# Two-layer hybrid encoder with attention, gated recurrence and product-key experts

A Trainium2 kernel in Tile, and a series of changes to it. Each change is traced through the code, then its result is given.

The kernel builds a list of jobs for two layers and traces them in order; a job with `src` loads a weight block, splits it into high and low fp32r parts and multiplies it with the activations on TensorE, and its `post` drains the PSUM bank one turn later. Attention, the recurrence `lru` and the top-k selection are Python generators that the main loop steps between jobs, paced by estimated engine time, with `lru_until`, `drained` and `drain` forcing them forward where a buffer is reused. The large tiles `mixA`, `mixB0`, `mixG`, `GA`, `GB0` and others take turns in the one-slot tags `gA`, `gB0`, `gB1` and `gB2`. Tile derives the semaphores and slot waits from the order in which reads and writes are traced, so correctness rests on that order.

## The inputs

The reference program's inputs, by name, type and shape:

~~~text
x: float32 [1, 256, 1024]
c: float32 [1, 1024]
w_ada: float32 [2, 1024, 6144]
b_ada: float32 [2, 6144]
w_in: float32 [2, 1024, 8960]
b_gate: float32 [2, 4096]
a_sink: float32 [2, 8]
b_rpb: float32 [2, 8, 15, 31]
c_lambda: float32 [2, 4, 64]
c_norm_g: float32 [2, 512]
d_conv_w: float32 [2, 4, 512]
d_conv_b: float32 [2, 512]
d_wa: float32 [2, 2, 8, 64, 64]
d_ba: float32 [2, 2, 512]
d_wx: float32 [2, 2, 8, 64, 64]
d_bx: float32 [2, 2, 512]
d_lam: float32 [2, 2, 512]
w_branch: float32 [2, 4, 512, 1024]
w_out: float32 [2, 1024, 1024]
ln_g: float32 [2, 2, 1024]
ln_b: float32 [2, 2, 1024]
p_wq: float32 [2, 1024, 2048]
p_subkeys: float32 [2, 8, 2, 128, 128]
p_u: float32 [2, 16384, 1024]
p_v: float32 [2, 16384, 1024]
~~~

## The kernel

This version passes the check below. Parts that the changes do not touch are left out, as marked.

~~~python
import math
from collections import deque
from contextlib import ExitStack
from itertools import cycle
import numpy as np
import concourse.bass as bass
import concourse.tile as tile
from concourse import mybir
F32 = mybir.dt.float32
F32R = mybir.dt.float32r
BF = mybir.dt.bfloat16
F16 = mybir.dt.float16
I32 = mybir.dt.int32
U32 = mybir.dt.uint32
AF = mybir.ActivationFunctionType
OP = mybir.AluOpType
AX = mybir.AxisListType.X
DEPTH, T, D = 2, 256, 1024
NC8 = 8
ALPHA = (2.0 * DEPTH) ** 0.25
EPS = 1e-5
NEG = -1e30
NAREA = 3
NCAND = 4 * 16 + 12 * 4
LATE = 320 + DEPTH * 384
NB = 4
VLAST = 3
GSCALE = 4096.0
P_BADA, P_BG, P_LNG, P_LNB = 0, 96, 160, 192
P_NG, P_CW, P_CB, P_BA, P_BX, P_LAM = 224, 232, 264, 272, 288, 304
NPRM = 320
C_ID, C_IOTA, C_COS, C_SIN, C_MASK = 0, 128, 256, 512, 768
NCST = 1216
AQ, AK, AV, BQ, BK, BV, CQ, CK, CV, DX, DG, GATE = 0, 4, 5, 6, 10, 14, 18, 22, 26, 30, 34, 38
ADA = [n for m in range(8) for n in (8 + m, m)] + list(range(16, 48))
class Background:
    def __init__(self, width):
        self.active, self.pending = [None] * width, deque()
    def add(self, make):
        self.pending.append(make)
    def step(self, lane):
        if self.active[lane] is None:
            if not self.pending:
                return None
            self.active[lane] = self.pending.popleft()(lane)
        try:
            return next(self.active[lane])
        except StopIteration:
            self.active[lane] = None
            return 0.0
    def round(self):
        return any([self.step(i) is not None for i in range(len(self.active))])
    def run(self, budget):
        while budget > 0:
            c = self.step(0)
            if c is None:
                return 0.0
            budget -= c
        return -budget
class InOrder:
    def __init__(self, tc, engine):
        self.tc, self.engine = tc, engine
    def __getattr__(self, name):
        f = getattr(self.engine, name)
        return lambda *a, **k: self.tc.keep_in_program_order(f(*a, **k))
class Job:
    def __init__(self, src=None, mm=None, post=None, func=None, pre=None):
        self.src, self.mm, self.post, self.func, self.pre = src, mm, post, func, pre
        self.ready, self.hooks, self.area, self.split = False, [], False, None
def hybrid_encoder(tc, A, stop=None, dump=None):
    nc = tc.nc
    es = ExitStack()
    with es:
        pass
        pp = es.enter_context(tc.tile_pool(name="persist", bufs=1))
        big = es.enter_context(tc.tile_pool(name="big", bufs=1))
        hp = es.enter_context(tc.tile_pool(name="hp", bufs=1))
        st = es.enter_context(tc.tile_pool(name="stream", bufs=2))
        wk = es.enter_context(tc.tile_pool(name="work", bufs=2))
        dr = es.enter_context(tc.tile_pool(name="dram", bufs=1, space=bass.MemoryType.DRAM))
        ps = es.enter_context(tc.tile_pool(name="psum", bufs=1, space=bass.MemoryType.PSUM))
        _body(tc, nc, A, pp, big, hp, st, wk, ps, dr, stop, dump)
def _body(tc, nc, A, pp, big, hp, st, wk, ps, dr, stop, dump):
    V, S, PE = nc.vector, nc.scalar, nc.tensor
    VB, SB = InOrder(tc, V), InOrder(tc, S)
    def bank(k, shape, dt=F32, name="bk"):
        return ps.tile(shape, dt, name=f"{name}{k}", tag=f"k{k}")
    prm = pp.tile([128, NPRM], F32, name="prm")
    nc.sync.dma_start(prm, A["prm"])
    xd = dr.tile([128, NC8, T], F32, name="xd")
    mods = [pp.tile([128, 48], F32, name=f"mods{l}") for l in range(DEPTH)]
    sink = pp.tile([128, 16], F32, name="sink")
    lam = pp.tile([128, DEPTH], F32, name="lamv")
    cst = pp.tile([128, C_MASK], F32, name="cst")
    ident, iota = (cst[:, o:o + 128] for o in (C_ID, C_IOTA))
    cos, sin = cst[:, C_COS:C_COS + T], cst[:, C_SIN:C_SIN + T]
    mska = pp.tile([128, 2, 128], BF, name="mska")
    mskb = pp.tile([128, 64], BF, name="mskb")
    idbf = pp.tile([128, 128], BF, name="idbf")
    iota16 = pp.tile([128, 128], F16, name="iota16")
    ones = pp.tile([128, 1], F32, name="ones")
    sp2 = pp.tile([128, 16], F32, name="sp2")
    spn = pp.tile([128, 16], F32, name="spn")
    hba = pp.tile([128, 32], F32, name="hba")
    hbg = pp.tile([128, 64], F32, name="hbg")
    fold = pp.tile([128, 2, 2, NC8], F32, name="fold")
    opsc = pp.tile([128, NC8], F32, name="opsc")
    state = {"left": [], "leaving": []}
    def make_cact(parts=(0, 1)):
        if 0 in parts:
            state["cact"] = wk.tile([128, D], F32, name="cact", tag="cx", bufs=1)
            S.dma_start(state["cact"], bass.AP(tensor=A["c"].tensor, offset=A["c"].offset, ap=[[0, 128], [1, D]]))
        if 1 in parts:
            for k in range(2):
                c = state["cact"][:, k * 512:(k + 1) * 512]
                th = wk.tile([128, 512], F32, name="silu", tag=f"e{k}", bufs=1)
# ... lines 117 to 120 left out
    def late_setup():
# ... lines 122 to 139 left out
        s4 = wk.tile([128, DEPTH, 2], F32, name="lams", tag="tiny")
        V.tensor_reduce(s4.rearrange("p l a -> p (l a)"), d2, AX, OP.add)
        e4 = wk.tile([128, DEPTH, 2], F32, name="lame", tag="tiny")
# ... lines 143 to 147 left out
        w = wk.tile([128, 6, 16], F32, name="sp", tag="tiny")
# ... lines 149 to 164 left out
    def drain():
        drain_small()
        drain_small()
        while any([b.round() for b in bgs.values()]):
            pass
    def drained(b):
        while b.round():
            pass
    def drain_small():
        for make in state["left"]:
            bgs["small"].add(make)
        state["left"], state["leaving"] = state["leaving"], []
        drained(bgs["small"])
    def split_hi(hi, src, scale=1.0):
        return S.activation(hi, src, AF.Copy, scale=scale)
    def split_lo(lo, src, hi):
        return V.tensor_tensor(lo, src, hi.bitcast(F32), op=OP.subtract)
    def prod(out, whi, wlo, xhi, xlo, n, start=True, stop=True):
        for c in range(n):
            PE.matmul(out, wlo(c), xhi(c), start=start and c == 0, stop=False)
            PE.matmul(out, whi(c), xlo(c), start=False, stop=False)
            PE.matmul(out, whi(c), xhi(c), start=False, stop=stop and c == n - 1)
# ... lines 187 to 192 left out
    def ada_sum(l, i, buf, ks=(0, 1)):
        for k in ks:
            n = ADA[2 * i + k]
            V.tensor_tensor_reduce(out=buf[:, k], in0=buf[:, k], in1=state["cact"], scale=1.0,
                                   scalar=prm[:, P_BADA + 48 * l + n:P_BADA + 48 * l + n + 1],
                                   op0=OP.mult, op1=OP.add, accum_out=mods[l][:, n:n + 1])
    def mains(ks):
        state["banks"] = cycle(ks)
    def main_bank(shape, name):
        return bank(next(state["banks"]), shape, name=name)
    def new_chunks(name):
        return big.tile([128, 8, T], F32, name=name, tag="gB2")
    def new_areas(tag, more=0):
        state["areas"] = big.tile([128, NAREA, 2, NC8, 128], F32R, name="areas", tag="gB0")
        state["raws"] = big.tile([128, NAREA * D + more], F32, name="raws", tag=tag)
    def area_load(i, j):
        nc.sync.dma_start(state["raws"][:, i * D:(i + 1) * D], j.src)
    def area_split(i, j):
        raw = state["raws"][:, i * D:(i + 1) * D].rearrange("p (c m) -> p c m", c=NC8)
        j.split = state["areas"][:, i, 0], state["areas"][:, i, 1]
        split_hi(j.split[0], raw)
        split_lo(j.split[1], raw, j.split[0])
    def behind(*ins):
        es = ExitStack()
        for i in ins:
            es.enter_context(tc.issue_after(i.ins))
        return es
    def new_h():
        hi = hp.tile([128, NC8, T], F32R, name="hhi", tag="hhi")
        lo = hp.tile([128, NC8, T], F32R, name="hlo", tag="hlo")
        return hi, lo
    def stats(r, m, direct):
        if m == 0:
            state["ss"] = wk.tile([128, 2, T], F32, name="lnss", tag="pts", bufs=2)
# ... lines 227 to 230 left out
        sq = wk.tile([128, T], F32, name="sq", tag="t1k", bufs=5)
# ... lines 232 to 238 left out
    def rsqrt(y, hv):
        w = wk.tile([128, 2, 2], F32, name="newton", tag="newton")
# ... lines 241 to 245 left out
    def bcast_col(out, col):
        PE.transpose(out, col.to_broadcast([128, 128]), ident)
    def norm(r, emit):
# ... lines 249 to 252 left out
        stp = bank(7, [128, 2, 2], name="lnst")
        for i, xs in enumerate((state["rs"], [state["ss"][:, 1]])):
            for k, x in enumerate(xs):
                for t in range(2):
                    PE.matmul(stp[:, i, t:t + 1], x[:, t * 128:(t + 1) * 128], ones, start=i == k == t == 0, stop=k == len(xs) - 1,
                              skip_group_check=True)
        w = wk.tile([128, 4, 2], F32, name="lnw", tag="lnw")
        V.tensor_scalar(w[:, 0], stp[:, 0], -1.0 / D, None, op0=OP.mult)
        V.tensor_scalar(w[:, 1], stp[:, 1], 1.0 / D, EPS, op0=OP.mult, op1=OP.add)
        for t in range(2):
            V.scalar_tensor_tensor(w[:, 2, t:t + 1], w[:, 0, t:t + 1], w[:, 0, t:t + 1], w[:, 1, t:t + 1], op0=OP.mult, op1=OP.subtract)
        V.tensor_scalar(w[:, 3], w[:, 2], -0.5, EPS / 2, op0=OP.mult, op1=OP.max)
        rs = wk.tile([128, 2, 2], F32, name="rs", tag="rs")
        rsqrt(rs[:, 0], w[:, 3])
# ... lines 267 to 272 left out
        for ms in ((0,), (1, 2), (3, 4), (5, 6), (7,)):
            for i, op in enumerate((OP.mult, OP.add)):
                for m in ms:
                    V.tensor_tensor(r[:, m], r[:, m], b[i], op=op)
            for m in ms:
                emit(m)
    def norm_to_h(r, hi, lo, sc, sh, g, b):
# ... lines 280 to 286 left out
        def emit(m):
            h = wk.tile([128, T], F32, name="hf", tag="t1k", bufs=5)
# ... lines 289 to 293 left out
            S.activation(r[:, m], r[:, m], AF.Identity, scale=fold[:, 1, 0, m:m + 1], bias=fold[:, 1, 1, m:m + 1])
        S.dma_start(xd, r)
        state["behind"] = (marks["hi"], marks["lo"])
    jobs = []
    begin_areas = []
    def areas_of(js, before, n):
        for i, j in enumerate(js[:NAREA]):
            j.area = True
            before[n].hooks.append(lambda i=i, j=j: area_load(i, j))
            before[n + 1 + i].hooks.append(lambda i=i, j=j: area_split(i, j))
    def start_chunk(m):
        ada_sum(0, m, state["ada"][:, m])
        if m == 0:
            state["h"] = new_h()
        hi, lo = state["h"]
        x = state["x"][:, m]
        V.tensor_scalar(opsc[:, m:m + 1], mods[0][:, 8 + m:9 + m], 1.0, None, op0=OP.add)
        h = wk.tile([128, T], F32, name="hf", tag="t1k", bufs=5)
        S.activation(h, x, AF.Identity, scale=opsc[:, m:m + 1], bias=mods[0][:, m:m + 1])
        split_hi(hi[:, m], h)
        split_lo(lo[:, m], h, hi[:, m])
    def start_x():
# ... lines 316 to 319 left out
        state["ada"] = big.tile([128, 8, 2, D], F32, name="ada0", tag="gA")
        for m in range(NC8):
            ada_load(0, m, state["ada"][:, m])
            if m % 2 == 1 and m // 2 < NAREA:
                j = begin_areas[0][m // 2]
                area_load(m // 2, j)
                area_split(m // 2, j)
        load(NAREA + NRAW)
    def start_end():
        x = state["x"]
        S.activation(x, x, AF.Copy, scale=ALPHA)
        S.dma_start(xd, x)
    def layer(l):
        pv = lambda o, w=1: prm[:, o:o + w]
        def mix_begin():
            m = big.tile([128, 64, T], F32, name="mixA", tag="gA")
            state["m"] = m
            state["bh"] = [big.tile([128, 24, T], F32R, name="mixB0", tag="gB0"), None]
            state["gt"] = big.tile([128, 32, T], F32, name="mixG", tag="gB1")
            mains((0, 1, 5))
            state["ab"] = []
            state["scans"] = 0
            mf = m.rearrange("p a b -> p (a b)")
            state["wblk"] = big.tile([128, 16, 128], F32, name="wblk", tag="gB2")
# ... lines 344 to 347 left out
            load_bias()
        def w_in_job(n, post):
            def mm(hi, lo):
                out = main_bank([128, T], name="main")
                state["out"] = out
                xh, xl = state["h"]
                prod(out, lambda c: hi[:, c], lambda c: lo[:, c], lambda c: xh[:, c], lambda c: xl[:, c], NC8)
                return out
            return Job(src=A["w_in"][l, n], mm=mm, post=post)
        def rope_post(n, slot, scale):
            def post(out):
                dst = state["m"][:, slot]
                rot = wk.tile([128, T], F32, name="ropet", tag="t1k", bufs=5)
                S.activation(dst, out, AF.Copy, scale=scale)
                for a, b in ((0, 32), (32, 0), (64, 96), (96, 64)):
                    nc.sync.dma_start(rot[a:a + 32], dst[b:b + 32])
                def gen(lane):
                    yield 0.0
                    V.tensor_tensor(dst, dst, cos, op=OP.mult)
                    V.tensor_tensor(rot, rot, sin, op=OP.mult)
                    V.tensor_tensor(dst, dst, rot, op=OP.add)
                state["leaving"].append(gen)
            return post
        def copy_post(slot, scale=1.0):
            def post(out):
                S.activation(state["m"][:, slot], out, AF.Copy, scale=scale)
            return post
        def v_post(dst):
            def post(out):
                raw = wk.tile([128, T], F32, name="vx", tag="t1k", bufs=5)
                S.activation(raw, out, AF.Copy)
                def gen(lane):
                    yield 0.0
                    p = bank(2, [128, 2, 128], name="vt")
                    for t in range(2):
                        PE.transpose(p[:, t], raw[:, t * 128:(t + 1) * 128], ident)
                    V.tensor_copy(dst(), p)
                state["leaving"].append(gen)
            return post
        def vdst(slot, n, k):
            def f():
                v = state["m"][:, slot:slot + n].rearrange("p a b -> p (a b)").rearrange("p (t e) -> p t e", t=2)
                return v[:, :, k * 128:(k + 1) * 128]
            return f
        def vtok(slot, n):
            return state["m"][:, slot:slot + n].rearrange("p a b -> p (a b)").rearrange("p (t e) -> p t e", t=2)
        def bchunk(a, k):
            k = 16 * a + k
            return state["bh"][0][:, k] if k < 24 else state["bh"][1][:, k - 24]
        def bsplit(src, k):
            split_hi(bchunk(0, k), src)
            split_lo(bchunk(1, k), src, bchunk(0, k))
# ... lines 400 to 406 left out
        def e_tile(lane, g):
            if lane == 0:
                return wk.tile([128, 2, T], F32, name="e", tag=f"e{g}", bufs=1)
            return wk.tile([128, 2, T], F32, name="e", tag="pts", bufs=2)
        def pair(lane, branch, c):
# ... lines 412 to 427 left out
            for g, h in enumerate(heads):
                w = wk.tile([128, 5, 2], F32, name="aw", tag=f"aw{g}", bufs=2)
# ... lines 430 to 436 left out
                else:
                    for t in range(2):
                        V.tensor_tensor_reduce(out=e[:, t], in0=s[g][:, t], in1=state["bias"][:, t, h], scale=1.0, scalar=-3e38,
                                               op0=OP.add, op1=OP.max, accum_out=w[:, 0, t:t + 1])
                    V.tensor_scalar(w[:, 1], w[:, 0], -1.0, None, op0=OP.mult)
                    for t in range(2):
# ... lines 443 to 458 left out
            for kc in range(2):
                for g, h in enumerate(heads):
                    v = vtok(21, 1)[:, kc, 64 * g:64 * g + 64] if branch == 0 else vtok(22, 4)[:, kc, 64 * h:64 * h + 64]
                    PE.matmul(o[64 * g:64 * g + 64], v, es[g][:, kc], start=kc == 0, stop=kc == 1)
            bsplit(o, 4 * branch + c)
            state["ab"].append(c)
        def pairs(branch):
            def gen(lane):
                for c in range(4):
                    yield from pair(lane, branch, c)
            return gen
# ... lines 470 to 474 left out
        def head_c(lane, c):
            m = state["m"]
            e = []
            w = wk.tile([128, 2, 5, 2], F32, name="cw", tag="cw", bufs=2)
            s = [bank(3 + g, [128, 2, T], name="s") for g in range(2)]
            q, k = m[:, 13 + c], m[:, 17 + c]
            for t in range(2):
                for g in range(2):
                    p = slice(64 * g, 64 * g + 64)
                    PE.matmul(s[g][:, t], q[p, t * 128:(t + 1) * 128], k[p], start=True, stop=True)
            for g in range(2):
                V.tensor_reduce(w[:, g, 0], s[g], AX, OP.max)
                V.tensor_scalar(w[:, g, 1], w[:, g, 0], -1.0, None, op0=OP.mult)
                e.append(e_tile(c % 2, g))
                for t in range(2):
                    S.activation(e[g][:, t], s[g][:, t], AF.Exp, bias=w[:, g, 1, t:t + 1], accum_out=w[:, g, 2, t:t + 1])
            yield 2.9, 1.6
            V.reciprocal(w[:, :, 4], w[:, :, 2])
            V.tensor_scalar(w[:, 1, 4], w[:, 1, 4], lam[:, l:l + 1], -1.0, op0=OP.mult, op1=OP.mult)
            for t in range(2):
                V.tensor_scalar(e[1][:, t], e[1][:, t], w[:, 1, 4, t:t + 1], None, op0=OP.mult)
                V.scalar_tensor_tensor(e[0][:, t], e[0][:, t], w[:, 0, 4, t:t + 1], e[1][:, t], op0=OP.mult, op1=OP.add)
            yield 0.0, 1.9
            yield 0.0, 0.0
            pts = to_keys(e[0], 0)
            def tail(lane):
                yield 0.0, 0.0
                o = bank(6 + c % 2, [128, T], name="oc")
                for kc in range(2):
                    PE.matmul(o, vtok(26, 4)[:, kc, 128 * c:128 * c + 128], pts[:, kc], start=kc == 0, stop=kc == 1)
                od = m[:, 13 + c]
                S.activation(od, o, AF.Copy)
                sq = wk.tile([128, T], F32, name="sqc", tag="t1k", bufs=5)
                S.activation(sq, o, AF.Square)
                yield 0.8, 0.0
                stc = bank(2, [128, 2], name="stc")
                for t in range(2):
                    PE.matmul(stc[:, t:t + 1], sq[:, t * 128:(t + 1) * 128], ones, start=True, stop=True)
                ms = wk.tile([128, 2, 2], F32, name="msc", tag="cms", bufs=2)
                V.tensor_scalar(ms[:, 0], stc, 0.5 / 128, EPS / 2, op0=OP.mult, op1=OP.add)
                rsqrt(ms[:, 1], ms[:, 0])
                yield 0.0, 1.0
                yield 0.0, 0.0
                rb = bank(2, [128, T], name="rbc")
                for t in range(2):
                    bcast_col(rb[:, t * 128:(t + 1) * 128], ms[:, 1, t:t + 1])
                ng = wk.tile([128, 1], F32, name="ngc", tag="cng", bufs=2)
                V.tensor_scalar(ng, pv(P_NG + 4 * l + c), 1.0 - (0.8 - 0.6 * math.exp(-0.3 * l)), None, op0=OP.mult)
                V.scalar_tensor_tensor(od, od, ng, rb, op0=OP.mult, op1=OP.mult)
                bsplit(od, 8 + c)
            bgs["tail"].add(tail)
        def lru(lane):
            m = state["m"]
# ... lines 528 to 531 left out
            for c in range(4):
                cw = lambda k: pv(P_CW + 16 * l + 4 * k + c)
                V.tensor_scalar(xc[:, c], dxp[:, c, 0:T], cw(0), pv(P_CB + 4 * l + c), op0=OP.mult, op1=OP.add)
                for k in range(1, 4):
                    V.scalar_tensor_tensor(xc[:, c], dxp[:, c, k:k + T], cw(k), xc[:, c], op0=OP.mult, op1=OP.add)
                yield 0.0, 1.8
            parts = [[gt[:, 8 + 12 * d + 4 * i:12 + 12 * d + 4 * i] for i in range(3)] for d in range(2)]
            for d, (tr, ti, aa) in enumerate(parts):
                for c in range(4):
                    z = bank(2, [128, 2, T], name="z")
                    for i in range(2):
                        PE.matmul(z[:, i], wblk[:, 8 * i + 4 * d + c], xc[:, c], start=True, stop=True)
                    col = 8 * l + 4 * d + c
                    S.activation(tr[:, c], z[:, 0], AF.Tanh, scale=0.5, bias=hba[:, col:col + 1])
                    S.activation(ti[:, c], z[:, 1], AF.Tanh, scale=0.5, bias=hba[:, 16 + col:16 + col + 1])
                    S.activation(aa[:, c], tr[:, c], AF.Exp, scale=spn[:, col:col + 1], bias=spn[:, col:col + 1])
                    S.activation(tr[:, c], tr[:, c], AF.Tanh, scale=sp2[:, col:col + 1], bias=sp2[:, col:col + 1])
                    V.scalar_tensor_tensor(ti[:, c], ti[:, c], 1.0, xc[:, c], op0=OP.add, op1=OP.mult)
                    yield 2.1, 0.4
            state["bh"][1] = big.tile([128, 8, T], F32R, name="mixB2", tag="gB2")
            for tr, ti, aa in parts:
                S.activation(tr, tr, AF.Sqrt)
            yield 4.6, 0.0
            for d, (tr, ti, aa) in enumerate(parts):
                for c in range(4):
                    V.scalar_tensor_tensor(tr[:, c], aa[:, c], 1.0, tr[:, c], op0=OP.add, op1=OP.mult)
                    V.scalar_tensor_tensor(tr[:, c], tr[:, c], 0.5, ti[:, c], op0=OP.mult, op1=OP.mult)
                    dst = hf[:, c] if d == 0 else ti[:, c]
                    f = (lambda a: a) if d == 0 else (lambda a: a[:, ::-1])
                    V.tensor_tensor_scan(f(dst), f(aa[:, c]), f(tr[:, c]), 0.0, OP.mult, OP.add)
                    state["scans"] = 4 * d + c + 1
                    if d == 0:
                        yield 0.0, 1.6
# ... lines 565 to 568 left out
                    yield 0.4, 2.8
        jobs.append(Job(func=mix_begin))
        first = len(jobs)
        def add(name, *gens):
            jobs.append(Job(func=lambda: [bgs[name].add(g) for g in gens]))
        def gelu_post(slot):
            def post(out):
                S.activation(state["m"][:, slot], out, AF.Gelu_apprx_tanh)
            return post
        for c in range(4):
            jobs.append(w_in_job(DG + c, gelu_post(30 + c)))
        for c in range(4):
            jobs.append(w_in_job(AQ + c, rope_post(AQ + c, c, 0.125)))
        jobs.append(w_in_job(AK, rope_post(AK, 4, 1.0)))
        jobs.append(w_in_job(AV, v_post(vdst(21, 1, 0))))
        for c in range(4):
            def dxpost(out, c=c):
                S.activation(state["dxp"][:, c, 2:2 + T], out, AF.Copy)
            jobs.append(w_in_job(DX + c, dxpost))
            if c == 0:
                add("attn", pairs(0))
        add("lru", lru)
        for c in range(4):
            jobs.append(w_in_job(BQ + c, copy_post(5 + c, 0.125)))
        for c in range(4):
            jobs.append(w_in_job(BK + c, copy_post(9 + c)))
        for c in range(4):
            jobs.append(w_in_job(BV + c, v_post(vdst(22, 4, c))))
        add("attn", pairs(1))
        for c in range(4):
            jobs.append(w_in_job(CQ + c, rope_post(CQ + c, 13 + c, 0.125)))
        for c in range(4):
            jobs.append(w_in_job(CK + c, rope_post(CK + c, 17 + c, 1.0)))
        for c in range(4):
            jobs.append(w_in_job(CV + c, v_post(vdst(26, 4, c))))
        begin_areas.append([j for j in jobs[first:] if j.src is not None])
        def gate_post(k):
            def post(out):
                S.activation(state["gt"][:, k], out, AF.Tanh, scale=0.5, bias=hbg[:, 32 * l + k:32 * l + k + 1])
            return post
        def lru_until(n):
            while state["scans"] < n:
                bgs["lru"].step(0)
        for i, k in enumerate((4, 5, 6, 7, 0, 1, 2, 3) + tuple(range(8, 32))):
            if i == 4:
                jobs.append(Job(func=lambda: lru_until(1)))
            if i == 8:
                jobs.append(Job(func=lambda: lru_until(4)))
            if i == 20:
                jobs.append(Job(func=lambda: drained(bgs["lru"])))
            jobs.append(w_in_job(GATE + k, gate_post(k)))
            if i == 3:
                def heads(lane):
                    lru_until(1)
                    for c in range(4):
                        yield from head_c(lane, c)
                        yield 0.0, 0.0
                add("attn", heads)
        def merge_begin():
            while len(state["ab"]) < 8:
                bgs["attn"].round()
            state["mx"] = new_h()
            state["r"] = state["m"][:, 5:13]
            nc.sync.dma_start(state["r"], xd)
        jobs.append(Job(func=merge_begin))
        def branch_job(m, half):
            def mm(hi, lo):
                out = main_bank([128, 2, T], name="main")
                for b in range(2):
                    o = 4 * (2 * half + b)
                    prod(out[:, b], lambda c: hi[:, 4 * b + c], lambda c: lo[:, 4 * b + c],
                         lambda c: bchunk(0, o + c), lambda c: bchunk(1, o + c), 4)
                return out
            def post(out):
                gt = state["gt"].rearrange("p (b m) t -> p b m t", m=NC8)[:, 2 * half:2 * half + 2, m]
                acc0 = state["m"][:, 39 + 2 * m:41 + 2 * m]
                t = wk.tile([128, 2, T], F32, name="gm", tag="pts", bufs=2) if half else acc0
                V.scalar_tensor_tensor(t, gt, 1.0, out, op0=OP.add, op1=OP.mult)
                if half:
                    V.tensor_tensor(t, t, acc0, op=OP.add)
                    acc = wk.tile([128, T], F32, name="gacc", tag="t1k", bufs=5)
                    V.tensor_tensor(acc, t[:, 0], t[:, 1], op=OP.add)
                    xh, xl = state["mx"]
                    split_hi(xh[:, m], acc, scale=0.5)
                    V.scalar_tensor_tensor(xl[:, m], acc, 0.5, xh[:, m].bitcast(F32), op0=OP.mult, op1=OP.subtract)
            return Job(src=A["w_br"][l, m, half], mm=mm, post=post)
        for half in range(2):
            for m in range(NC8):
                jobs.append(branch_job(m, half))
            if half == 0:
                jobs.append(Job(func=drain))
        def stage(i):
            buf = state["m"][:, 55:63].rearrange("p (a b) c -> p a (b c)", a=2)
            ada_load(l, 8 + i // 2, buf, i % 2)
        def staged(i):
            buf = state["m"][:, 55:63].rearrange("p (a b) c -> p a (b c)", a=2)
            ada_sum(l, 8 + i // 2, buf, (i % 2,))
        w = [j for j in jobs[first:] if j.src is not None][4:]
        for i in range(24 if l == 0 else 0):
            w[8 * i // 3].hooks.append(lambda i=i: stage(i))
            w[8 * i // 3 + 3].hooks.append(lambda i=i: staged(i))
        def out_begin():
            new_areas("gB1")
            sk = new_chunks("subk").rearrange("p a (b c) -> p (a b) c", b=2)
            nc.sync.dma_start(sk, A["subk"][l])
            state["sk"] = sk
        def out_job(m):
            def mm(hi, lo):
                out = main_bank([128, T], name="main")
                xh, xl = state["mx"]
                prod(out, lambda c: hi[:, c], lambda c: lo[:, c], lambda c: xh[:, c], lambda c: xl[:, c], NC8)
                return out
            def post(out):
                r = state["r"][:, m]
                V.scalar_tensor_tensor(r, out, mods[l][:, 16 + m:17 + m], r, op0=OP.mult, op1=OP.add)
                stats(r, m, 1)
            return Job(src=A["w_out"][l, m], mm=mm, post=post)
        outs = []
        for m in range(NC8):
            outs.append(out_job(m))
            jobs.append(outs[-1])
            if m == 0:
                jobs.append(Job(func=out_begin))
        def ln1():
            state["h"] = new_h()
            hi, lo = state["h"]
            norm_to_h(state["r"], hi, lo, mods[l][:, 32:40], mods[l][:, 24:32],
                      pv(P_LNG + 16 * l, 8), pv(P_LNB + 16 * l, 8))
        jobs.append(Job(func=ln1))
        def peer_begin():
            mains((0, 1, 5))
            state["GA"] = big.tile([128, 64, T], F32, name="GA", tag="gA")
            tk = big.tile([128, 8192], F32, name="topk", tag="gB1")
# ... lines 702 to 726 left out
            state["ijg"] = wk.tile([128, T // NB, 4, NB, 2], F16, name="ijg", tag="cx", bufs=1)
            state["GB0"] = None
            state["jc"] = 0
            state["tok"] = 0
        jobs.append(Job(func=peer_begin))
        def top16(sets):
            for val, vals, idx, rep in sets:
                VB.max(vals[:, 0:8], val)
            for val, vals, idx, rep in sets:
                VB.match_replace(rep, vals[:, 0:8], val, -3e38)
            for val, vals, idx, rep in sets:
                VB.max(vals[:, 8:16], rep)
            for val, vals, idx, rep in sets:
                VB.max_index(idx[:, 0:8], vals[:, 0:8], val)
            for val, vals, idx, rep in sets:
                VB.max_index(idx[:, 8:16], vals[:, 8:16], rep)
        def scores_gen(k, q):
            def gen(lane):
# ... lines 745 to 751 left out
                def top(lane):
                    top16([(s[:, t], tk["sv"][t][:, k], tk["si"][:, 16 * t + k], tk["rep"][t]) for t in range(2)])
                    yield 2.05
                bgs["topk"].add(top)
            return gen
        def select_gen():
# ... lines 758 to 771 left out
            VB.tensor_tensor(g, tv, tv[:, :, 0:1].to_broadcast([128, 16, 16]), op=OP.subtract)
            SB.activation(g, g, AF.Exp)
            SB.activation(tk["sif"], tk["si"], AF.Copy)
            pos = tk["tp"].rearrange("p a b -> p (a b)").bitcast(I32)
            ia, ib, ja, jb, jc = tk["ia"]
# ... lines 777 to 781 left out
            yield 1.6
            two = lambda x: x[:, :, None].to_broadcast([128, T, 2])
            VB.scalar_tensor_tensor(jc, pos, 64.0, jb, op0=OP.is_lt, op1=OP.mult)
            VB.scalar_tensor_tensor(fa[:, 0], two(ib), -12.0, two(ia), op0=OP.add, op1=OP.max)
            VB.tensor_tensor(fa[:, 1], two(ja), two(jc), op=OP.add)
            sm = wk.tile([128, 2, 16], F32, name="gsum", tag="tiny")
# ... lines 788 to 806 left out
        def select_end(t):
            tk = state["tk"]
            tt = slice(t * 128, (t + 1) * 128)
            p = bank(2, [128, 3, 128], name="ijg")
            for i, a in enumerate((tk["ij"][:, 0, tt], tk["ij"][:, 1, tt], tk["g"].rearrange("p a b -> p (a b)")[:, tt])):
                PE.transpose(p[:, i], a, ident)
            yield 0.7
            nb = 128 // NB
            pairs = lambda i: p[:, i].rearrange("p (b n) -> p b n", n=NB)[:, :, :, None].to_broadcast([128, nb, NB, 2])
            ijg = state["ijg"][:, t * nb:(t + 1) * nb]
            for i in range(2):
                SB.activation(ijg[:, :, i], pairs(i), AF.Copy)
            SB.activation(ijg[:, :, 2], pairs(2), AF.Copy, scale=GSCALE)
            VB.scalar_tensor_tensor(ijg[:, :, 3], pairs(2), GSCALE, ijg[:, :, 2], op0=OP.mult, op1=OP.subtract)
            yield 0.6
        def slots(lo, hi):
            out = []
            for a, b, key in ((0, 64, "GA"), (64, 88, "GB0"), (88, 96, "GB2"), (96, 128, "GB1")):
                x, y = max(a, lo), min(b, hi)
                if x < y:
                    out.append(state[key][:, x - a:y - a])
            return out
        def weights_gen():
            flat = lambda x: x.rearrange("p a t (c k) -> p (a t) c k", k=2)
            twice = lambda x: x.rearrange("p a t k -> p (a t) k")[:, :, None, :].to_broadcast([128, 2 * NB, 64, 2])
            def onehots(t0):
                ijg = state["ijg"][:, t0 // NB]
                eq = wk.tile([128, 2, NB, 128], F16, name="ohe", tag="pts", bufs=2)
                a = wk.tile([128, 2, NB, 128], F16, name="oha", tag=f"e{t0 // NB % 2}", bufs=1)
# ... lines 836 to 841 left out
            state["GB0"] = big.tile([128, 24, T], F32, name="GB0", tag="gB0")
            state["GB2"] = big.tile([128, 8, T], F32, name="GB2", tag="gB2")
            state["GB1"] = big.tile([128, 32, T], F32, name="GB1", tag="gB1")
# ... lines 845 to 871 left out
        def topk_all(lane):
            yield from select_gen()
            yield from weights_gen()
        def wq_job(k):
            def mm(hi, lo):
                out = main_bank([128, T], name="main")
                xh, xl = state["h"]
                prod(out, lambda c: hi[:, c], lambda c: lo[:, c], lambda c: xh[:, c], lambda c: xl[:, c], NC8)
                return out
            def post(out):
                q = wk.tile([128, T], F32, name="qf", tag="t1k", bufs=5)
                S.activation(q, out, AF.Copy)
                state["leaving"].append(scores_gen(k, q))
                if k == 15:
                    drain_small()
                    drain_small()
                    bgs["topk"].add(topk_all)
            return Job(src=A["p_wq"][l, k], mm=mm, post=post)
        for k in range(16):
            jobs.append(wq_job(k))
        areas_of(jobs[-16:], outs, 4)
        def u_job(j):
            def mm(hi, lo):
                out = main_bank([128, T], name="main")
                xh, xl = state["h"]
                prod(out, lambda c: hi[:, c], lambda c: lo[:, c], lambda c: xh[:, c], lambda c: xl[:, c], NC8)
                return out
            def post(out):
                while j >= 64 and state["GB0"] is None:
                    bgs["topk"].step(0)
                dst = slots(j, j + 1)[0][:, 0]
                n = state["tok"]
                if n:
                    t = wk.tile([128, T], F32, name="gel", tag="t1k", bufs=5)
                    S.activation(t[:, :n], out[:, :n], AF.Gelu_apprx_tanh)
                    if n < T:
                        S.activation(dst[:, n:], out[:, n:], AF.Gelu_apprx_tanh)
                    V.tensor_tensor(dst[:, :n], dst[:, :n], t[:, :n], op=OP.mult)
                else:
                    S.activation(dst, out, AF.Gelu_apprx_tanh)
                state["jc"] = j + 1
            return Job(src=A["p_u"][l, j], mm=mm, post=post)
        for j in range(128):
            jobs.append(u_job(j))
        def v_begin():
            drain()
            state["acc4"] = [bank(k, [128, 512], name="vacc") for k in range(4)]
        jobs.append(Job(func=v_begin))
        def v_job(j):
            def pre():
                src = slots(j, j + 1)[0][:, 0]
                tag = ("e0", "e1", "pts", "pts")[j % 4]
                w = wk.tile([128, 2, T], F32R, name="wv", tag=tag, bufs=2 if tag == "pts" else 1)
# ... lines 925 to 934 left out
            def mm(hi, lo):
                held.append((hi, lo) + state.pop(("wv", j)))
                if j < 128 - VLAST:
                    for b in range(4):
                        three(b, *held[-1], j == 0, False)
                    held.clear()
                elif j == 127:
                    for b in range(4):
                        for i, x in enumerate(held):
                            three(b, *x, False, i == VLAST - 1)
                        take(b)
                        if b:
                            turn(b - 1)
                    turn(3)
            return Job(src=A["p_v"][l, j], mm=mm, pre=pre)
        held = []
        def take(b):
# ... lines 952 to 971 left out
        def vstage(i, k):
            if k == 0:
                state["ada", i % 2] = hp.tile([128, 2, D], F32, name="adav", tag=("hhi", "hlo")[i % 2])
            ada_load(*todo[i], state["ada", i % 2], k)
        for j in range(128):
            vjobs.append(v_job(j))
            jobs.append(vjobs[-1])
            if j in (0, 2):
                vjobs[-1].hooks.append(lambda j=j: make_cact((j // 2,)))
            if j == 110:
                jobs.append(Job(func=load_r))
        for i in range(len(todo)):
            for k in range(2):
                n = (10 if len(todo) < 12 else 5) * i + 2 * k
                vjobs[n].hooks.append(lambda i=i, k=k: vstage(i, k))
                vjobs[n + 4].hooks.append(lambda i=i, k=k: ada_sum(*todo[i], state["ada", i % 2], (k,)))
        if l + 1 < DEPTH:
            state["vjobs"] = vjobs
        def ln2():
            r = state["r"]
            gq = wk.tile([128, NC8], F32, name="gq", tag="gq", bufs=1)
# ... lines 993 to 1002 left out
            else:
                def emit(m):
                    S.activation(r[:, m], r[:, m], AF.Identity, scale=g[:, m:m + 1], bias=b[:, m:m + 1])
                    nc.sync.dma_start(A["out"][:, m], r[:, m])
                norm(r, emit)
        jobs.append(Job(func=ln2))
    jobs.append(Job(func=start_x))
    for m in range(NC8):
        jobs.append(Job(func=lambda m=m: start_chunk(m)))
    jobs.append(Job(func=start_end))
    jobs.append(Job(func=late_setup))
    for l in range(DEPTH):
        layer(l)
    for j in begin_areas[0][:NAREA]:
        j.area = True
    areas_of(begin_areas[1], state["vjobs"], 121)
    if stop is not None:
        jobs = jobs[:stop(jobs)]
    if dump is not None:
        state["dump"] = dump
    srcs = [j for j in jobs if j.src is not None]
    nload = nsplit = 0
    NRAW, LOOK = 3, 2
    PACE, EASY = (1.4, 1.6), 1.8
    def load(n):
        nonlocal nload
        while nload < min(n, len(srcs)):
            j = srcs[nload]
            if not j.area:
                j.raw = st.tile([128, NC8, 128], F32, name="raw", tag="raw", bufs=NRAW)
                state["load"] = nc.sync.dma_start(j.raw.rearrange("p a b -> p (a b)"), j.src)
            nload += 1
    def split_his(n):
        nonlocal nsplit
        lows = []
        while nsplit < min(n, len(srcs)):
            j = srcs[nsplit]
            if not j.area:
                load(nsplit + 1)
                hi = st.tile([128, NC8, 128], F32R, name="whi", tag="whi", bufs=LOOK + 1)
                lo = st.tile([128, NC8, 128], F32R, name="wlo", tag="wlo", bufs=LOOK + 1)
# ... lines 1044 to 1048 left out
    def split_los(lows):
        for x in lows:
            split_lo(*x)
        ahead = 0
        n = nsplit
        while ahead < NRAW and n < len(srcs):
            ahead += not srcs[n].area
            n += 1
        load(n)
    over = 0.0
    debt = 0.0, 0.0
    k = 0
    last = None
    for i, j in enumerate(jobs):
        if j.func is not None:
            if last is not None:
                last()
                last = None
            j.func()
            continue
        if j.pre is not None and not j.ready:
# ... lines 1070 to 1078 left out
        with behind(*state.get("behind", ())):
            lows = split_his(k + 1 + LOOK)
            if lows:
                state["behind"] = ()
        hi, lo = j.split
        for f in j.hooks:
            f()
        debt = [max(0.0, d - p) for d, p in zip(debt, PACE)]
        for name in ("attn", "tail", "lru"):
            if name != "lru" or max(debt) < EASY or k % 3 == 0:
                debt = [d + c for d, c in zip(debt, bgs[name].step(0) or (0.0, 0.0))]
        over = bgs["topk"].run(1.6 - over)
        split_los(lows)
        out = j.mm(hi, lo)
        if j.post is not None:
            last = lambda p=j.post, o=out: p(o)
        k += 1
    if last is not None:
        last()
# ... lines 1098 to 1113 left out
def _cols(a, n):
    return a.reshape(-1, n, 128).transpose(2, 0, 1).reshape(128, -1)
def _blocks(w):
    L, K, N = w.shape
    return np.ascontiguousarray(w.reshape(L, K // 128, 128, N // 128, 128).transpose(0, 3, 2, 1, 4)).reshape(L, N // 128, 128, K)
def layout(i):
# ... lines 1120 to 1136 left out
    z = np.zeros((DEPTH, 128, 2, 2, 4, 128), np.float32)
    for k, n in enumerate(("d_wa", "d_wx")):
        b = i[n].reshape(DEPTH, 2, 4, 2, 64, 64)
        for s in range(2):
# ... lines 1141 to 1157 left out
def kernel(**inputs):
# ... lines 1159 to 1162 left out
    aps = {n: nc.dram_tensor(f"in_{n}", a.shape, mybir.dt.from_np(a.dtype), kind="ExternalInput").ap() for n, a in arrays.items()}
    aps["out"] = nc.dram_tensor("out_x", (128, NC8, T), F32, kind="ExternalOutput").ap()
# ... lines 1165 to 1170 left out
~~~

## The check

Each version is built for the chip and then run in the instruction-level simulator with its race detector on. The run must end, and the outputs must be finite and agree with the reference within bounds. A version can fail by a data race (a PSUM bank conflict among them), a semaphore race, a deadlock, NaN or inf, wrong values, a read of memory that it has not written, or a refusal by the build. The simulator fills memory that was never written with NaN and refuses most reads of bytes that still belong to an earlier tile. Tile gives a tile its slot at its first write; tiles of one tag take their slots in the order in which the code first writes them, while other ready work may be reordered; a deadlock over slots is found when the kernel is built.

## Change 1, to the kernel above

~~~diff
--- before.py
+++ after.py
@@ -666,7 +666,7 @@
         w = [j for j in jobs[first:] if j.src is not None][4:]
         for i in range(24 if l == 0 else 0):
             w[8 * i // 3].hooks.append(lambda i=i: stage(i))
-            w[8 * i // 3 + 3].hooks.append(lambda i=i: staged(i))
+            w[8 * i // 3 + 5].hooks.append(lambda i=i: staged(i))
         def out_begin():
             new_areas("gB1")
             sk = new_chunks("subk").rearrange("p a (b c) -> p (a b) c", b=2)
~~~

The hook `staged(i)`, which sums the half of the ada buffer that `stage(i)` loads, moves from three to five weight jobs after that load. Two things are to be checked: whether `staged(i)` is traced before `stage(i + 2)` reloads the same half of `state["m"][:, 55:63]`, and whether every `staged` hook still lands on an entry of `w` that runs before its columns of `mods[0]` are read.

`stage(i)` loads half `i % 2` of the buffer, `staged(i)` sums the same half in place through `ada_sum`, and `stage(i + 2)` is the next load of that half, at `w[8 * (i + 2) // 3]`. For i = 0 the sum is at index 5 and the reload at 5; for i = 1 they are at 7 and 8; for i = 2 at 10 and 10. Every three steps add 8 to both. Where they share a job, `staged(i)` was appended two iterations before `stage(i + 2)`, and `for f in j.hooks:` runs the list in order. The sum is always traced before the reload, so the DMA waits for it.

For i = 23 the sum is at 61 + 5 = 66. Behind `first` stand 38 projection jobs, 32 gates and 16 branch jobs, so `w` has 82 entries and `w[66]` is the first branch job. `ADA[16 + i]` is 16 + i, so these sums fill columns 16 to 39 of `mods[0]`. Their readers, the `out_job` posts and `ln1`, come after all branch jobs. `ijg`, to which `cact` yields tag `cx`, is made only in `peer_begin`.

Verdict: it passes the check.

Result: the version passed the check.

## Change 2, to the kernel above

~~~diff
--- before.py
+++ after.py
@@ -889,7 +889,7 @@
             return Job(src=A["p_wq"][l, k], mm=mm, post=post)
         for k in range(16):
             jobs.append(wq_job(k))
-        areas_of(jobs[-16:], outs, 4)
+        areas_of(jobs[-16:], outs, 2)
         def u_job(j):
             def mm(hi, lo):
                 out = main_bank([128, T], name="main")
~~~

The loads of the three areas for the first `wq_job` weights move from the hooks of `outs[4]` to those of `outs[2]`, and their splits move with them. Two things are to be checked: whether `out_begin` has made `areas` and `raws` before the first `area_load` is traced, and whether all readers of `mixB0` and `mixG` precede the new tiles' first writes in `gB0` and `gB1`.

The job list holds `outs[0]`, then `out_begin`, then `outs[1]` to `outs[7]`. A job with `func` runs in its turn, so `new_areas("gB1")` sets `state["areas"]` and `state["raws"]` one job before `outs[1]`. With n = 2 the three `area_load` hooks run at `outs[2]` and the splits at `outs[3]`, `outs[4]` and `outs[5]`, each after its load. Both tiles exist by then, and the `wq_job` jobs that use `j.split` follow `ln1` and `peer_begin`.

`mixB0` is read through `bchunk` in the `mm` of the 16 branch jobs, all before `outs[0]`. `mixG` is read as `gt` in their posts. A post is held in the single variable `last`, so at `outs[2]` only a post from `outs[1]` can be outstanding. `lru` works in `mixG`, and `pair` and the tails that `heads` queues write `mixB0` through `bsplit`, but `Job(func=drain)` between the branch halves empties every background queue. So every accessor is traced before the first write of `raws` in `gB1` and of `areas` in `gB0`. Those writes wait only on earlier work, no circle forms, and `topk` takes `gB1` after the splits.

Verdict: it passes the check.

Result: the version passed the check.

## Change 3, to the kernel above

~~~diff
--- before.py
+++ after.py
@@ -585,18 +585,21 @@
             def dxpost(out, c=c):
                 S.activation(state["dxp"][:, c, 2:2 + T], out, AF.Copy)
             jobs.append(w_in_job(DX + c, dxpost))
-            if c == 0:
+            if c == 1:
                 add("attn", pairs(0))
         add("lru", lru)
+        for c in range(4):
+            jobs.append(w_in_job(DG + c, copy_post(30 + c)))
         for c in range(4):
             jobs.append(w_in_job(BQ + c, copy_post(5 + c, 0.125)))
         for c in range(4):
             jobs.append(w_in_job(BK + c, copy_post(9 + c)))
         for c in range(4):
             jobs.append(w_in_job(BV + c, v_post(vdst(22, 4, c))))
-        add("attn", pairs(1))
         for c in range(4):
             jobs.append(w_in_job(CQ + c, rope_post(CQ + c, 13 + c, 0.125)))
+            if c == 1:
+                add("attn", pairs(1))
         for c in range(4):
             jobs.append(w_in_job(CK + c, rope_post(CK + c, 17 + c, 1.0)))
         for c in range(4):
@@ -606,24 +609,17 @@
             def post(out):
                 S.activation(state["gt"][:, k], out, AF.Tanh, scale=0.5, bias=hbg[:, 32 * l + k:32 * l + k + 1])
             return post
-        def lru_until(n):
-            while state["scans"] < n:
-                bgs["lru"].step(0)
-        for i, k in enumerate((4, 5, 6, 7, 0, 1, 2, 3) + tuple(range(8, 32))):
-            if i == 4:
-                jobs.append(Job(func=lambda: lru_until(1)))
-            if i == 8:
-                jobs.append(Job(func=lambda: lru_until(4)))
-            if i == 20:
-                jobs.append(Job(func=lambda: drained(bgs["lru"])))
+        for k in range(32):
             jobs.append(w_in_job(GATE + k, gate_post(k)))
-            if i == 3:
+            if k == 3:
                 def heads(lane):
-                    lru_until(1)
+                    drained(bgs["lru"])
                     for c in range(4):
                         yield from head_c(lane, c)
-                        yield 0.0, 0.0
+                        yield 0.0
                 add("attn", heads)
+            if k == 14:
+                jobs.append(Job(func=lambda: drained(bgs["lru"])))
         def merge_begin():
             while len(state["ab"]) < 8:
                 bgs["attn"].round()
~~~

The change adds four `DG` jobs with `copy_post`, queues `pairs(0)` and `pairs(1)` later, runs the gates in plain order and replaces the `lru_until` calls with `drained`. Two things are to be checked: whether slots 30 to 33 of `state["m"]` hold the activated values when they are consumed, and whether each `gate_post` write to `gt` is traced after `lru` last reads those columns.

`gelu_post(30 + c)` writes the `Gelu_apprx_tanh` of the `DG + c` product into slot 30 + c. The added jobs multiply the same block `A["w_in"][l, n]` with the same `state["h"]`, and `copy_post(30 + c)` writes the product with `AF.Copy` into the same slot. The line that reads the slots is among those left out; by the names they gate the result of the D recurrence in `lru`, which is complete only with the backward scans. `lru` is queued just before these jobs and stepped at most once per job while the copies are traced. It yields four times in the convolution, eight in the `Tanh` loop, once after `Sqrt` and four times in the forward scans, so its backward scans start no earlier than step eighteen. All four copies are traced before that, and the gate is the raw projection.

`parts` puts the forward `tr` in columns 8 to 11 and `ti` in 12 to 15, and gates 8 to 14 write columns 8 to 14. The `drained` job stands after gate 14; the `drained` in `heads` runs only when `heads` starts, behind both `pairs`. No line ties that start to gate 8, which is a second fault. The slots 30 to 33 are spoiled first, 28 jobs before gate 0 at the earliest copy. The output is wrong.

Verdict: it gives wrong values.

Result: the version gave wrong values.

~~~text
output 0 (1, 256, 1024): relative error 5.127e-01 (under 2e-2 is asked for); farthest at (0, 234, 958): -5.747645378112793 for 0.7039082050323486
~~~

## Change 4, on top of change 1

~~~diff
--- before.py
+++ after.py
@@ -550,7 +550,7 @@
                     yield 2.1, 0.4
             state["bh"][1] = big.tile([128, 8, T], F32R, name="mixB2", tag="gB2")
             for tr, ti, aa in parts:
-                S.activation(tr, tr, AF.Sqrt)
+                SB.activation(tr, tr, AF.Sqrt)
             yield 4.6, 0.0
             for d, (tr, ti, aa) in enumerate(parts):
                 for c in range(4):
~~~

The `Sqrt` activations in `lru` are issued through `SB`, which passes each to `keep_in_program_order`, instead of through `S`. Two things are to be checked: whether the added order edges form no cycle with the waits for tile slots and with the other `SB` and `VB` instructions, and whether each `Sqrt` still runs between the last `Tanh` write of `tr` and its first later read.

Both `Sqrt` calls write `tr`, a slice of `mixG`, in place, so they open no tile and add no slot wait. The new edges run from earlier to later traced instructions. The printed `SB` and `VB` calls in `top16`, `select_gen` and `select_end` belong to the top-k work that `wq_job` posts start. In layer 0 that work follows the `Sqrt` calls, and its `topk` tile can enter the one slot of `gB1` only after `mixG` and its accessors are done. In layer 1 the `Sqrt` calls follow layer 0's top-k work, which `drain()` in `v_begin` empties, and the new `mixG` needs `gB1` back from `GB1`, a tile of that work. The edges follow the order of the trace, as these slot waits do, so no cycle forms.

Inside `lru` the eight steps that write `S.activation(tr[:, c], tr[:, c], AF.Tanh` are traced before the `Sqrt` loop. The first later reader, `V.scalar_tensor_tensor(tr[:, c], aa[:, c], 1.0, tr[:, c]`, follows the next `yield`. The engine and operands are unchanged, and Tile orders both dependences through `mixG`.

Verdict: it passes the check.

Result: the version passed the check.

## Change 5, on top of change 2

~~~diff
--- before.py
+++ after.py
@@ -300,7 +300,7 @@
         for i, j in enumerate(js[:NAREA]):
             j.area = True
             before[n].hooks.append(lambda i=i, j=j: area_load(i, j))
-            before[n + 1 + i].hooks.append(lambda i=i, j=j: area_split(i, j))
+            before[n + 2 + i].hooks.append(lambda i=i, j=j: area_split(i, j))
     def start_chunk(m):
         ada_sum(0, m, state["ada"][:, m])
         if m == 0:
@@ -550,7 +550,7 @@
                     yield 2.1, 0.4
             state["bh"][1] = big.tile([128, 8, T], F32R, name="mixB2", tag="gB2")
             for tr, ti, aa in parts:
-                S.activation(tr, tr, AF.Sqrt)
+                SB.activation(tr, tr, AF.Sqrt)
             yield 4.6, 0.0
             for d, (tr, ti, aa) in enumerate(parts):
                 for c in range(4):
~~~

Each `area_split` hook moves one job further from its `area_load`, and `lru`'s `Sqrt` activations go through `SB`. Two things are to be checked: whether every split, in both uses of `areas_of`, is traced before its weights are needed and before `raws` loses its slot, and whether keeping the `Sqrt` instructions in program order leaves no cycle with slot waits or other ordered instructions.

In the use with `outs` and n = 2, the loads are at `outs[2]` and the splits at `outs[4]`, `outs[5]` and `outs[6]`, inside a list of eight. The `wq_job` weights and the `topk` tile, which takes `gB1` from `raws`, come after `outs[7]`, `ln1` and `peer_begin`. In the use with `state["vjobs"]` and n = 121, the loads are at 121 and the splits at 123, 124 and 125 of 128. Their weights serve the first three `DG` jobs of layer 1, behind `ln2` and `mix_begin`; `mix_begin` makes the next printed tenants of `gA`, `gB0`, `gB1` and `gB2`. Every split follows its load and precedes its use.

The `Sqrt` calls rewrite `tr` inside `mixG`, so they open no slot. Their order edges point forward in the trace. Layer 0's later `VB` and `SB` work uses `topk`, which enters `gB1` only after `mixG` is released. Layer 1's `Sqrt` calls follow that work, since `drain()` in `v_begin` empties it and the new `mixG` waits for `GB1` to leave `gB1`. The edges follow the order of the trace, as these waits do, and close no cycle.

Verdict: it passes the check.

Result: the version passed the check.
